# A change to a kernel

A Trainium2 kernel in raw Bass. Each change is traced through the code before it is run; then its result is given, and at the end why.

## The inputs

From the reference program:

~~~python
D_MODEL = 1024
BATCH = 1
SEQ = 256
DEPTH = 1
MEM_LEN = 256
EPS = 1e-6
S5_WIDTH = 512
S5_GROUP = 16
S5_GROUPS = S5_WIDTH // S5_GROUP
S5_STATE = 64
SGU_WIDTH = 1024
SGU_HEADS = 8
SGU_HEAD_DIM = SGU_WIDTH // SGU_HEADS
CHUNK = 128
XATTN_HEADS = 4
XATTN_HEAD_DIM = D_MODEL // XATTN_HEADS
D_FF = ((8 * D_MODEL // 3 + 255) // 256) * 256
OFF_U = S5_WIDTH
OFF_V = OFF_U + SGU_WIDTH
OFF_GA = OFF_V + SGU_WIDTH
OFF_GB = OFF_GA + D_MODEL
IN_COLS = OFF_GB + D_MODEL
DEPTH_2 = 2
GRID_W = 64
CTX_LEN = 256
HEAD_DIM = 64
BRANCH_WIDTH = D_MODEL // 2
FOURIER_GROUP_DIM = 64
FOURIER_GROUPS = BRANCH_WIDTH // FOURIER_GROUP_DIM
CONV_WIDTH = BRANCH_WIDTH
CONV_KERNEL = 31
GQA_Q_HEADS = BRANCH_WIDTH // HEAD_DIM
GQA_GROUP = 4
GQA_KV_HEADS = GQA_Q_HEADS // GQA_GROUP
DIFF_QK_DIM = HEAD_DIM
DIFF_V_DIM = 2 * HEAD_DIM
DIFF_HEADS = BRANCH_WIDTH // DIFF_V_DIM
N_BRANCH = 4
FFN_HIDDEN = -(-8 * D_MODEL // (3 * 256)) * 256
ROPE_BASE = 10000.0
Q_BLOCK = 128
LN_EPS = 1e-5
def setup_inputs(seed=0):
    out = dict(first_inputs(seed))
    for name, value in second_inputs(seed + 1).items():
        if name != "x":
            out[name + "_2"] = value
    return out
def setup_inputs(seed=0):
    import zlib
    import numpy as np
    out = dict(_drawn_inputs(seed))
    spreads = {}
    factors = {'mix_norm_g': 4.762,
     's5_lam_re': 8.0,
     's5_lam_im': 3.506,
     's5_log_step': 3.547,
     's5_b_re': 4.925,
     's5_b_im': 4.935,
     's5_c_re': 4.946,
     's5_c_im': 4.872,
     'sgu_ln_g': 8.0,
     'sgu_ln_b': 8.0,
     'sgu_bias': 7.574,
     'xattn_norm_g': 8.0,
     'mem_norm_g': 8.0,
     'ffn_norm_g': 3.892,
     'norm_mix_2': 8.0,
     'conv_b_2': 8.0,
     'conv_ln_g_2': 8.0,
     'conv_ln_b_2': 8.0,
     'q_norm_2': 8.0,
     'k_norm_2': 8.0,
     'lam_q1_2': 4.222,
     'lam_k1_2': 3.076,
     'lam_q2_2': 3.802,
     'lam_k2_2': 5.47,
     'diff_norm_2': 8.0,
     'norm_ffn_2': 6.851,
     'final_norm_2': 2.904}
    for name, (base, spread) in spreads.items():
        noise = np.random.default_rng([zlib.crc32(name.encode()), seed]).standard_normal(out[name].shape)
        drawn = base * np.exp(spread * noise) if base else spread * noise
        out[name] = __import__('jax').numpy.asarray(drawn.astype(out[name].dtype))
    for name, factor in factors.items():
        out[name] = (out[name] * factor).astype(out[name].dtype)
    return out
~~~

## The kernel

This version passes the check below. Parts that the changes do not touch are left out, as marked.

~~~python
from contextlib import ExitStack
import concourse.bass as bass
from concourse import mybir
import numpy as np
F32 = mybir.dt.float32
F32R = mybir.dt.float32r
ALU = mybir.AluOpType
ACT = mybir.ActivationFunctionType
AX = mybir.AxisListType
P = 128
T = 256
D = 1024
DC = D // P
# ... lines 14 to 17 left out
GROUPS, STATE, CH = 32, 64, 16
TILES = 2 * GROUPS // 2
# ... lines 20 to 24 left out
HEAD = 64
# ... lines 26 to 33 left out
ADA_GROUPS = 6
# ... lines 35 to 37 left out
    for name, rows in (("mix_norm_g", 8), ("mem_norm_g", 8), ("xattn_norm_g", 8), ("ffn_norm_g", 8),
                       ("final_norm_g", 8), ("norm_mix_2", 16), ("norm_ffn_2", 16), ("final_norm_2", 8),
                       ("c_2", 8), ("c_ctx_2", 8), ("s5_d", 4), ("conv_b_2", 8), ("conv_ln_g_2", 8),
                       ("conv_ln_b_2", 8)):
# ... lines 42 to 79 left out
class Unit:
    def __init__(self, first, turn=0):
        self.first, self.turn = first, turn
    def plus(self, k):
        return Unit(self.first + k, self.turn)
    def count(self, k=0):
        return self.first + 4 * self.turn + k
    def quarter(self):
        at = self.first + (ADA_UNITS if self.first >= BEFORE_ADA else 0)
        return at // 4 + 1 + self.turn
def build(nc, t, out, consts):
    ctx = ExitStack()
    with ctx:
        def sb(name, shape, dt=F32):
            return ctx.enter_context(nc.sbuf_tensor(name, shape, dt))
        def sem(name):
# ... lines 96 to 101 stand in the diff
        hx = sb("hx", [P, DC, T])
        hc = sb("hc", [P, DC, T])
        kv = sb("kv", [P, 5632])
        ident = sb("ident", [P, P])
# ... lines 106 to 110 left out
        dup = sb("dup", [P, 2, P])
# ... lines 112 to 114 left out
        masks = sb("masks", [P, 4])
# ... lines 116 to 121 left out
        flat = sb("flat", [P, 2])
# ... lines 123 to 125 left out
        rstd = sb("rstd", [P, T])
        m = sb("m", [P, DC, T])
        gate = sb("gate", [P, DC, T])
        over = ExitStack()
# ... lines 130 to 132 left out
        over = ExitStack()
# ... lines 134 to 140 left out
        over = ExitStack()
        with over:
            s5w = over.enter_context(nc.sbuf_tensor("s5w", [P, 11264], F32))
# ... lines 144 to 157 left out
        mem_kT = kv[:, 0:2048].rearrange("p (c t) -> p c t", c=DC)
        mem_v = kv[:, 2048:4096].rearrange("p (a n) -> p a n", a=2)
# ... lines 160 to 171 left out
        def store_of(key):
# ... lines 173 to 175 left out
            return exps, [work_r[:, at[x]:at[x] + n].rearrange("p (c q) -> p c q", q=T) for x in ("turned", "turned_rest")]
        def s5a(i):
            return s5w[:, 1024 * i:1024 * (i + 1)]
# ... lines 179 to 186 stand in the diff
        hi_s = s5w[:, 10752:11264].rearrange("p (n k) -> p n k", n=TILES)
        lo_c = kv[:, 4096:4608].rearrange("p (n k) -> p n k", n=TILES)
        lo_s = kv[:, 4608:5120].rearrange("p (n k) -> p n k", n=TILES)
        s5c = kv[:, 5120:5280].rearrange("p (i n) -> p i n", i=5)
        pw = kv[:, 5280:5472].rearrange("p (i n) -> p i n", i=6)
        xaT, xaR, yT = hc[:, 0:4, :], hc[:, 4:8, :], hc[:, 4:8, :]
        braw = s5w[:, 0:1024].rearrange("p (i n c) -> p i n c", i=2, n=TILES)
        bbar = s5w[:, 1024:2048].rearrange("p (i n c) -> p i n c", i=2, n=TILES)
# ... lines 195 to 201 stand in the diff
        score_bank = (M[:, 0, :], M[:, 1, :], L[:, 0, :])
        turned_bank = (M[:, 2, :], L[:, 1, :])
        head_bank = (L[:, 2, :], M[:, 3, :])
        landed = [sem(f"landed{i}") for i in range(RAW)]
        high_ready, rest_ready, unit_done, ada_done = sem("high_ready"), sem("rest_ready"), sem("unit_done"), sem("ada_done")
        bank_free = [sem(f"bank_free{i}") for i in range(4)]
        consts_in, params_in, s5_in, tokens_in = sem("consts_in"), sem("params_in"), sem("s5_in"), sem("tokens_in")
        rows_in, sgu_in, dft_in, lam_in = sem("rows_in"), sem("sgu_in"), sem("dft_in"), sem("lam_in")
        flats_set, dve_step, act_step, pool_step = sem("flats_set"), sem("dve_step"), sem("act_step"), sem("pool_step")
        turned, turned_out = sem("turned"), sem("turned_out")
        sq_ready, sum_ready, ms_ready, root_ready, scaled, n_high_ready, n_ready = [
            sem(x) for x in ("sq_ready", "sum_ready", "ms_ready", "root_ready", "scaled", "n_high_ready", "n_ready")]
        ada_row, ada_rows_in, mod_ready = sem("ada_row"), sem("ada_rows_in"), sem("mod_ready")
# ... lines 215 to 222 stand in the diff
            sem(x) for x in ("zv_ready", "zu_ready", "ln_sum", "ln_sq", "ln_root", "ln_ready", "sgu_mm", "sgu_out", "m_split")]
        h_ready, q_ready, k_ready, v_ready, scores, neg_max, expd, probs, probs_T, probs_T_high, attended, o_ready = [
            sem(x) for x in ("h_ready", "q_ready", "k_ready", "v_ready", "scores", "neg_max", "expd", "probs",
                             "probs_T", "probs_T_high", "attended", "o_ready")]
        probs_T_rest, op_high, op_rest = sem("probs_T_rest"), sem("op_high"), sem("op_rest")
        up_act, hid_ready = sem("up_act"), sem("hid_ready")
        z_ready, four1, four1c, four2 = sem("z_ready"), sem("four1"), sem("four1c"), sem("four2")
        conv_a, conv_sig, conv_step, conv_st, conv_stc, conv_root, conv_n, conv_pool = [
            sem(x) for x in ("conv_a", "conv_sig", "conv_step", "conv_st", "conv_stc", "conv_root", "conv_n", "conv_pool")]
        qk_raw, qk_sq, qk_sum, qk_ms, qk_root, qk_n, qk_rot, dq_raw, d_rot, kd_dup, kd_dupc = [
            sem(x) for x in ("qk_raw", "qk_sq", "qk_sum", "qk_ms", "qk_root", "qk_n", "qk_rot", "dq_raw", "d_rot",
                             "kd_dup", "kd_dupc")]
        on_sq, on_sum, on_ms, on_root = sem("on_sq"), sem("on_sum"), sem("on_ms"), sem("on_root")
# ... lines 236 to 238 left out
        def col(name, c, n=1):
            return cols[:, COLS[name] + c:COLS[name] + c + n]
# ... lines 241 to 258 left out
        def split_rest(dve, u):
            dve.wait_ge(high_ready, u.count(1))
            if u.first >= 2:
                dve.wait_ge(unit_done, u.count(-1))
            nc.vector.tensor_tensor(w_rest[:, u.first % 2, :], raw[:, u.first % 4, :],
                                    w_high[:, u.first % 4, :].bitcast(F32), ALU.subtract).then_inc(rest_ready, 1)
# ... lines 265 to 272 left out
        @block.sync
        def _(sp):
            for k, (name, dst) in enumerate((("ident", ident), ("dft64", dft64), ("swap", swap),
                                             ("pair_ones", pair_ones), ("masks", masks))):
                sp.dma_start(dst[:, :], consts[name]).then_inc(consts_in, 16)
            sp.dma_start(dup[:, :, :], consts["dup"].rearrange("p (a k) -> p a k", a=2)).then_inc(consts_in, 16)
            sp.dma_start(gate[:, :, :].rearrange("p a t -> p (a t)").rearrange("p (a n) -> p a n", a=2),
                         t["mem"][0].rearrange("(a p) n -> p a n", p=P)).then_inc(tokens_in, 16)
            def rows_of(ap):
                return ap.rearrange("l (r k) -> (l r) k", k=P) if len(ap.shape) == 2 else ap.rearrange("(r k) -> r k", k=P)
            at = 0
            flat_m = m[:, :, :].rearrange("p a t -> p (a t)")
            for name in COLS:
                src = rows_of(t[name])
                sp.dma_start(flat_m[at:at + src.shape[0], 0:P], src).then_inc(params_in, 16)
                at += src.shape[0]
            sp.dma_start(flat_m[0:2, P:2 * P], t["diff_norm_2"]).then_inc(params_in, 16)
            for k, name in enumerate(("q_norm_2", "k_norm_2")):
                for h in range(2):
                    sp.dma_start(flat_m[2 + 2 * k:4 + 2 * k, P + h * HEAD:P + (h + 1) * HEAD], t[name]).then_inc(params_in, 16)
# ... lines 293 to 319 left out
            def load_ffn(name, gate_w, up_w, down_w):
                gv, uv = (w.rearrange("(k p) n -> p k n", p=P) for w in (gate_w, up_w))
                def one(u, j, k):
                    half = (j - (k % 2)) * 128 if isinstance(j, int) else (u.turn * 512 + (k // 2) * 256)
# ... lines 324 to 400 left out
        def evacuated(eng, name):
            for b in range(4):
                eng.wait_ge(bank_free[b], after(name, b))
# ... lines 404 to 444 left out
        Q_AT = {"mem": (0, 512), "gqa": (3200, 256), "diff": (4480, 256)}
        def split_of(key, what, h):
# ... lines 447 to 449 left out
            if what == "q":
                q0, qw = Q_AT[kind]
# ... lines 452 to 473 left out
        def s5_tile(b):
            return 4 * (b % 4) + (16 if b < 4 else 0)
        @block.gpsimd
        def _(pool):
            n = [0]
            def link(ins):
                n[0] += 1
                ins.then_inc(pool_step, 1)
                pool.wait_ge(pool_step, n[0])
# ... lines 483 to 517 left out
                    link(nc.gpsimd.tensor_tensor(pw[:, 1, :], pw[:, 4, :], pw[:, 4, :], ALU.add))
# ... lines 519 to 525 stand in the diff
                    return x.unsqueeze(3).to_broadcast((P, 4, 16, 16))
                def low(x):
                    return x.unsqueeze(2).to_broadcast((P, 4, 16, 16))
                c4, s4 = (x[b % 2].rearrange("p r (a t) -> p r a t", a=16) for x in (tab_c, tab_s))
                one = rstd[:, :].rearrange("p (a t) -> p a t", a=16)
                link(nc.gpsimd.tensor_tensor(c4, up(hc_), low(lc_), ALU.mult))
                link(nc.gpsimd.tensor_tensor(s4, up(hs_), low(ls_), ALU.mult))
                link(nc.gpsimd.tensor_tensor(c4, c4, s4, ALU.subtract))
                link(nc.gpsimd.tensor_tensor(s4, up(hs_), low(lc_), ALU.mult))
                for r in range(4):
                    link(nc.gpsimd.tensor_tensor(one, hc_[:, r, :].unsqueeze(2).to_broadcast((P, 16, 16)),
# ... lines 537 to 549 stand in the diff
                pool.wait_ge(conv_step, CONV_STEPS * nf + HC)
                if nf == 0:
                    pool.sem_inc(conv_pool, 1)
                with pool.Fori(1, TAPS) as k:
                    for i in range(mine):
                        c, at = DVE_CHUNKS + i, base + (k - 1) * mine * 2 + 2 * i
                        pool.wait_ge(conv_pool, at)
                        nc.gpsimd.tensor_tensor(tmp, conv_in[:, c, bass.ds(k, T)],
                                                tapc[:, l, bass.ds(4 * k + c, 1)].to_broadcast((P, T)), ALU.mult).then_inc(conv_pool, 1)
                        pool.wait_ge(conv_pool, at + 1)
                        nc.gpsimd.tensor_tensor(acc[:, c, :], acc[:, c, :], tmp, ALU.add).then_inc(conv_pool, 1)
            for key in TASKS:
                if kind_of(key) == "gqa":
                    taps(FULL_OF[key[:2]], 0 if key[1] == "0" else 1)
                for at in range(-1, len(TASKS[key])):
                    for what, h, _, done in SPLITS[key, at]:
                        src = operand(key, what, h)
# ... lines 567 to 570 left out
        def _(pe):
# ... lines 572 to 594 left out
            def cols_linear(name, before={}):
                def one(u, j, k):
                    if isinstance(j, int) and j in before:
# ... lines 598 to 605 stand in the diff
                        for c in range(DC):
                            ins = product(L[:, k % 4, a * T:(a + 1) * T], wh[:, c, :], wr[:, c, :],
                                          n_high[:, c, a * P:(a + 1) * P], n_rest[:, c, a * P:(a + 1) * P],
                                          c == 0, c == DC - 1, weights_move=True)
                    ins.then_inc(unit_done, 1)
                each_unit(pe, name, one)
# ... lines 612 to 649 left out
            def norm(k):
                pe.wait_ge(sq_ready, k + 1)
                for c in range(DC):
                    ins = mm(M[:, 0, 0:T], ones[:, :], m[:, c, :], start=c == 0, stop=c == DC - 1)
                ins.then_inc(sum_ready, 1)
            def attention(key, before, parts_of, values_of):
# ... lines 656 to 694 left out
                        values(tasks[i - 1])
                values(tasks[-1])
                pe.wait_ge(expd, tasks[-1]["g"] + 1)
                pe.wait_ge(o_ready, NHEADS[key] - 1)
            pe.wait_ge(consts_in, 16 * 6)
            pe.wait_ge(params_in, 16 * (len(COLS) + 1 + 4 + 2 * LAYERS))
            flat_m = m[:, :, :].rearrange("p a t -> p (a t)")
            nc.tensor.transpose(M[:, 0, 0:NVEC], flat_m[0:NVEC, 0:P], ident[0:NVEC, 0:NVEC])
            nc.tensor.transpose(M[:, 0, P:P + 6], flat_m[0:6, P:2 * P], ident[0:6, 0:6])
            for l in range(LAYERS):
                nc.tensor.transpose(M[:, 1, l * P:l * P + TAPS * HC], flat_m[0:TAPS * HC, (2 + l) * P:(3 + l) * P],
                                    ident[0:TAPS * HC, 0:TAPS * HC])
                ins = nc.tensor.transpose(M[:, 1, 256 + l * 48:256 + (l + 1) * 48], flat_m[0:48, 1024 + l * P:1024 + (l + 1) * P],
                                          ident[0:48, 0:48])
            ins.then_inc(turned, 1)
            pe.wait_ge(turned_out, 4)
# ... lines 711 to 718 stand in the diff
            cols_linear("xa")
            def modulation(half):
                grp = half // 2
                if half == 0:
                    pe.wait_ge(silu_ready, 1)
                    pe.wait_ge(bank_free[0], after("xa", 0))
                    pe.wait_ge(bank_free[1], after("xa", 1))
                if half % 2 == 0 and grp >= 2:
                    pe.wait_ge(ada_row, grp - 1)
                for a in range(4 * half, 4 * half + 4):
                    v, kc = BEFORE_ADA + a, a % 8
                    pe.wait_ge(landed[v % 4], 16 * (v // 4 + 1))
                    for q in range(4):
# ... lines 732 to 766 stand in the diff
                        ins = mm(M[:, r, i * T:(i + 1) * T], BT[32 * r:32 * r + 32, i, 4 * d + c, :], x, start=True, stop=True)
# ... lines 768 to 786 stand in the diff
                ins = nc.tensor.transpose(M[:, 0, l * P:l * P + 96], ada_rows[:, l, :], ident[0:96, 0:96])
            ins.then_inc(turned, 1)
            pe.wait_ge(s5_yout, 8)
            pe.wait_ge(ada_row, ADA_GROUPS)
# ... lines 791 to 796 left out
            ins.then_inc(turned, 1)
            pe.wait_ge(ln_ready, 2)
            pe.wait_ge(turned_out, 4 + 8 + 1)
            for h in range(SGU_HEADS):
                for a in range(2):
                    dst = M[:, h // 2, h % 2 * T + a * P:h % 2 * T + (a + 1) * P]
# ... lines 803 to 840 left out
            for num, (p, l, s) in enumerate(PASSES):
# ... lines 842 to 877 left out
                def swap_halves(src, n, bank):
                    for c in range(n):
                        ins = mm(M[:, bank + c // 2, c % 2 * T:(c % 2 + 1) * T], swap[:, :], src[:, c, :], start=True, stop=True)
                    ins.then_inc(qk_rot, 1)
                def double_k():
                    if rx is not None:
                        pe.wait_ge(d_rot, 3 * rx + 1)
                    pe.wait_ge(qk_n, num + 1)
                    for h in range(2):
                        ins = mm(M[:, 2, h * T:(h + 1) * T], dup[:, h, :], qk[:, HC, :], start=True, stop=True)
                    ins.then_inc(kd_dup, 1)
                def swap_qk():
# ... lines 890 to 955 left out
            for b in range(4):
                a, half = b // 2, b % 2
# ... lines 958 to 961 left out
        def _(act):
            A = nc.scalar.activation
            rows2 = gate[:, :, :].rearrange("p a t -> p (a t)").rearrange("p (a n) -> p a n", a=2)
            def start_units(first):
                for k in range(3):
                    split_high(act, Unit(first + k))
            def linear(name, one, beside={}):
                def step(u, j, k):
                    ahead_high(act, u, last_of(name))
                    if one is not None:
                        act.wait_ge(unit_done, u.count(1))
                        ins = one(j, k, u)
                        if ins is not None:
                            ins.then_inc(bank_free[k % 4], 1)
                    if isinstance(j, int) and j in beside:
                        beside[j]()
                each_unit(act, name, step)
# ... lines 979 to 986 stand in the diff
                    act.wait_ge(mod_ready, 1)
                A(m[:, :, :], h[:, :, :], ACT.Square).then_inc(sq_ready, 1)
                act.wait_ge(ms_ready, k + 1)
                A(rstd[:, :], rstd[:, :], ACT.Sqrt).then_inc(root_ready, 1)
                if split:
                    for c in range(DC):
                        act.wait_ge(scaled, SCALED[k] + c + 1)
                        A(n_high[:, c, :], m[:, c, :], ACT.Identity, bias=shift(c)).then_inc(n_high_ready, 1)
            def attention(key):
# ... lines 996 to 998 left out
                def split(at):
                    for what, h, x, _ in SPLITS[key, at]:
# ... lines 1001 to 1004 left out
                        src = operand(key, what, h)
# ... lines 1006 to 1028 left out
            act.wait_ge(turned_out, 4)
            for i, name in enumerate(("c_2", "c_ctx_2")):
                ins = A(silu_c[:, :, i], col(name, 0, DC), ACT.Silu)
            ins.then_inc(silu_ready, 1)
            act.wait_ge(lam_dot, 2 * LAYERS)
# ... lines 1034 to 1055 stand in the diff
                if grp:
                    act.wait_ge(ada_rows_in, 16 * 8 * grp)
                flat_rope = rope[:, :, :].rearrange("p a t -> p (a t)")
                for q in range(4):
                    ins = A(flat_rope[32 * q:32 * q + 2, :], L[32 * q:32 * q + 2, grp % 2, :], ACT.Copy)
                    ins.then_inc(act_step, 1)
                act.wait_ge(act_step, 4 * (grp + 1))
                act.sem_inc(ada_row, 1)
                for q in range(4):
# ... lines 1065 to 1075 stand in the diff
            start_units(BEFORE_ADA)
            act.wait_ge(s5_yout, 8)
            act.dma_start(sgu_raw, t["sgu_w"][0].rearrange("h t s -> t h s")).then_inc(sgu_in, 16)
            act.dma_start(sgu_b, t["sgu_bias"][0].rearrange("(o h) t -> o (h t)", o=1)).then_inc(sgu_in, 16)
            lnv = m[:, :, :].rearrange("p a t -> p (a t)").rearrange("p (a n) -> p a n", a=2)
            act.dma_start(lnv[:, 0, :], t["sgu_ln_g"].partition_broadcast(P)).then_inc(sgu_in, 16)
            act.dma_start(lnv[:, 1, :], t["sgu_ln_b"].partition_broadcast(P)).then_inc(sgu_in, 16)
            act.wait_ge(s5_yout, 8)
# ... lines 1084 to 1086 left out
            act.wait_ge(turned, 1 + 4 * 2 + 8 + 1 + 1)
            A(sgu_wt.rearrange("p h t -> p (h t)"), M[:, 2:4, :].rearrange("p a n -> p (a n)"), ACT.Copy).then_inc(turned_out, 1)
# ... lines 1089 to 1122 left out
            def feed_forward(pre, k, h, shift):
                norm(k, h, shift)
                base = FC // 2 * HID_OF[pre]
                def one(j, k2, u):
# ... lines 1127 to 1160 left out
            for num, (p, l, s) in enumerate(PASSES):
# ... lines 1162 to 1197 left out
                if full:
                    out_to(p + "dq", dq, scale=HEAD ** -0.5,
                           beside={0: fourier_out, 1: squares})
                beside = {1: roots} if full else {}
# ... lines 1202 to 1263 left out
        def _(dve):
            V = nc.vector
            n = [0]
            def link(ins):
                n[0] += 1
                ins.then_inc(dve_step, 1)
                dve.wait_ge(dve_step, n[0])
            def linear(name, one=None, beside={}):
                def step(u, j, k):
                    ahead_rest(dve, u, last_of(name))
                    if one is not None:
                        dve.wait_ge(unit_done, u.count(1))
                        one(j, k, u)
                    if isinstance(j, int) and j in beside:
                        beside[j]()
                each_unit(dve, name, step)
            def norm(k, h, gain, shift, split=True, dst=None):
                dve.wait_ge(sum_ready, k + 1)
                V.tensor_scalar(rstd[:, :], M[:, 0, 0:T], 1.0 / D, EPS, ALU.mult, ALU.add).then_inc(ms_ready, 1)
                dve.wait_ge(root_ready, k + 1)
                link(V.reciprocal(rstd[:, :], rstd[:, :]))
                for c in range(DC):
                    V.scalar_tensor_tensor(m[:, c, :] if dst is None else dst[:, c, :], h[:, c, :], gain(c), rstd[:, :],
                                           ALU.mult, ALU.mult).then_inc(scaled, 1)
                if split:
                    for c in range(DC):
                        dve.wait_ge(n_high_ready, NHIGH[k] + c + 1)
                        ins = V.scalar_tensor_tensor(n_rest[:, c, :], m[:, c, :], shift(c), n_high[:, c, :].bitcast(F32),
                                                     ALU.add, ALU.subtract)
                    ins.then_inc(n_ready, 1)
            def turn_out(h, base):
                for b in range(4):
                    dve.wait_ge(turned, base + b + 1)
                    ins = V.tensor_copy(h[:, 2 * b:2 * b + 2, :].rearrange("p a t -> p (a t)"), M[:, b, :])
                    n[0] += 1
                    ins.then_inc(dve_step, 1)
                dve.wait_ge(dve_step, n[0])
                dve.sem_inc(h_ready, 1)
# ... lines 1302 to 1304 left out
            def add_to_h(name, h, gain):
                def one(j, k, u):
# ... lines 1307 to 1329 left out
            def attention(key, out_of, negl=None):
# ... lines 1331 to 1350 left out
                def turned_rest(x):
                    dve.wait_ge(probs_T_high, x["group"] + 1)
                    at = slice(x["qt"] * P, (x["qt"] + 1) * P)
                    V.tensor_tensor(tr[:, 0:nk // P, at], turned_bank[x["group"] % 2][:, 0:nk].rearrange("p (c q) -> p c q", q=P),
                                    th[:, 0:nk // P, at].bitcast(F32), ALU.subtract).then_inc(probs_T_rest, 1)
# ... lines 1356 to 1360 left out
                for i, x in enumerate(tasks):
# ... lines 1362 to 1365 left out
                        negative_max(tasks[i + 2])
                    if i and tasks[i - 1]["whole"]:
                        turned_rest(tasks[i - 1])
                turned_rest(tasks[-1])
                head_out(tasks[-1])
            dve.wait_ge(consts_in, 16 * 6)
            dve.wait_ge(turned, 1)
            V.tensor_copy(cols[:, :], M[:, 0, 0:NVEC]).then_inc(turned_out, 1)
            V.tensor_copy(cols2[:, :], M[:, 0, P:P + 6]).then_inc(turned_out, 1)
            V.tensor_copy(tapc[:, :, :], M[:, 1, 0:2 * P].rearrange("p (l k) -> p l k", l=2)[:, :, 0:TAPS * HC]).then_inc(turned_out, 1)
            V.tensor_copy(b_ada[:, :, :], M[:, 1, 256:352].rearrange("p (l k) -> p l k", l=2)).then_inc(turned_out, 1)
# ... lines 1377 to 1383 left out
            for l in range(LAYERS):
                link(V.tensor_tensor(lam[:, l, 4:5], lam[:, l, 3:4], lam[:, l, 2:3], ALU.subtract))
# ... lines 1386 to 1401 stand in the diff
                sl = slice(g * STATE, (g + 1) * STATE)
                for i in range(2):
                    link(V.tensor_scalar(rows[:, 3 + i, sl], rows[:, i, sl], rows[:, 2, g:g + 1], None, ALU.mult))
# ... lines 1405 to 1408 left out
            link(V.tensor_scalar(R(5), R(5), -big, None, ALU.add))
            link(V.scalar_tensor_tensor(R(6), R(5), -C1, R(4), ALU.mult, ALU.add))
# ... lines 1411 to 1416 stand in the diff
            link(V.scalar_tensor_tensor(R(6), R(10), 2.0, R(5), ALU.mult, ALU.mult))
# ... lines 1418 to 1432 left out
            link(V.tensor_tensor(R(9), R(6), R(0), ALU.mult))
# ... lines 1434 to 1489 stand in the diff
                    V.tensor_copy(yT[:, c, :], res[:, ::-1]).then_inc(s5_yout, 1)
                else:
# ... lines 1492 to 1497 stand in the diff
                    link(V.tensor_tensor(mod[:, l, s * 48:(s + 1) * 48], M[:, 0, l * P + s * 48:l * P + (s + 1) * 48], b_ada[:, l, :], ALU.add))
# ... lines 1499 to 1503 left out
            dve.sem_inc(mod_ready, 1)
# ... lines 1505 to 1548 left out
            one = lambda c: flat[:, 1:2]
# ... lines 1550 to 1756 left out
def shape_constants():
# ... lines 1758 to 1766 left out
    half = HEAD // 2
# ... lines 1768 to 1776 left out
    dup = np.concatenate([(i == j % HEAD) * 1.0, (i == HEAD + j % HEAD) * 1.0], 1)
    even = (np.arange(P) // CH) % 2 == 0
    masks = np.stack([even * 1.0, ~even * 1.0, even * -1.0, ~even * -1.0], 1)
    out = dict(ident=np.eye(P), dft64=dft64, dft256=dft256, rope=rope, swap=swap, dup=dup, pair_ones=same64 * 1.0, masks=masks)
    return {k: np.ascontiguousarray(v).astype(f) for k, v in out.items()}
def kernel(**inputs):
# ... lines 1783 to 1785 left out
    arrays, t, consts = {}, {}, {}
# ... lines 1787 to 1790 left out
    for name, a in shape_constants().items():
        arrays[f"const_{name}"] = a
        consts[name] = nc.dram_tensor(f"const_{name}", a.shape, mybir.dt.from_np(a.dtype), kind="ExternalInput").ap()
# ... lines 1794 to 1797 left out
~~~

## The check

Each version is built for the chip and then run in the instruction-level simulator with its race detector on. The run must end, and the outputs must be finite and agree with the reference within bounds. A version can fail by a data race, a semaphore race, a deadlock, NaN or inf, wrong values, a read of memory that it has not written, or a refusal by the build. The simulator fills memory that was never written with NaN and refuses most reads of bytes that still belong to an earlier tile. The race detector takes semaphore waits and drains, with what follows from them, as order. Queue order serves between TensorE's matmuls and transposes, except in the row-tile case below; on another engine it does not order a compute instruction's write after an earlier compute instruction's read, whatever the distance. It also counts as data races, when nothing orders them, two engines on one PSUM bank and 32-partition quadrant, reads included; two matmuls from different row tiles of one tiling mode into one bank and quadrant; and two Pool instructions in which different Q7 cores both read or both write the same 16 partitions, the cores being counted from each operand's start partition. A wait on an engine's compute instruction covers its earlier compute instructions. Most reads of SBUF or PSUM bytes last written under another tensor's name are refused, padding included.

## Change 1, to the kernel above

~~~diff
--- before.py
+++ after.py
@@ -96,6 +96,9 @@
             return ctx.enter_context(nc.semaphore(name))
         raw = sb("raw", [P, RAW, UNIT])
         w_high = sb("w_high", [P, RAW, UNIT], F32R)
+        over = ExitStack()
+        with over:
+            s5z = over.enter_context(nc.sbuf_tensor("s5z", [P, 4096], F32))
         w_rest = sb("w_rest", [P, REST, UNIT], F32R)
         n_high = sb("n_high", [P, DC, T], F32R)
         n_rest = sb("n_rest", [P, DC, T], F32R)
@@ -179,8 +182,9 @@
         q4 = "p (r t) -> p r t"
         tab_c = [s5a(0).rearrange(q4, r=4), s5a(2).rearrange(q4, r=4)]
         tab_s = [s5a(1).rearrange(q4, r=4), s5a(3).rearrange(q4, r=4)]
-        z1, z2, z3, z4 = (m[:, 0:4, :], m[:, 4:8, :], gate[:, 0:4, :], gate[:, 4:8, :])
-        z5, z6 = s5a(4).rearrange(q4, r=4), s5a(5).rearrange(q4, r=4)
+        zset = [(m[:, 0:4, :], gate[:, 0:4, :], s5a(4).rearrange(q4, r=4), s5a(5).rearrange(q4, r=4)),
+                [s5z[:, 1024 * i:1024 * (i + 1)].rearrange(q4, r=4) for i in range(4)]]
+        z_re, z_im = m[:, 4:8, :], gate[:, 4:8, :]
         BT = s5w[:, 6144:8192].rearrange("p (i n k) -> p i n k", i=2, n=8)
         CT = s5w[:, 8192:10240].rearrange("p (i n k) -> p i n k", i=2, n=8)
         hi_c = s5w[:, 10240:10752].rearrange("p (n k) -> p n k", n=TILES)
@@ -195,7 +199,7 @@
         btmp = s5w[:, 2048:2560].rearrange("p (n c) -> p n c", n=TILES)
         craw = s5w[:, 3072:4096].rearrange("p (i n k) -> p i n k", i=2, n=8)
         bblk = m[:, :, :].rearrange("p a t -> p (a t)").rearrange("p (i n g c) -> p i n g c", i=2, n=TILES, g=2)
-        cblk = gate[:, :, :].rearrange("p a t -> p (a t)").rearrange("p (i n g k) -> p i n g k", i=2, n=8, g=2)
+        cblk = hx[:, :, :].rearrange("p a t -> p (a t)").rearrange("p (i n g k) -> p i n g k", i=2, n=8, g=2)
         rows = s5w[0:TILES, 4096:4096 + 16 * P].rearrange("p (i k) -> p i k", i=16)
         L = ctx.enter_context(nc.psum_tensor("L", [P, 4, 512], F32))
         M = ctx.enter_context(nc.psum_tensor("M", [P, 4, 512], F32))
@@ -215,8 +219,8 @@
         silu_ready = sem("silu_ready")
         s5_act_in, s5_act, s5_coef_rows, s5_coef, s5_blk, s5_pow, s5_tab = [
             sem(x) for x in ("s5_act_in", "s5_act", "s5_coef_rows", "s5_coef", "s5_blk", "s5_pow", "s5_tab")]
-        s5_bt, s5_bu, s5_rot, s5_sum, s5_w, s5_y, s5_yout, xa_ready = [
-            sem(x) for x in ("s5_bt", "s5_bu", "s5_rot", "s5_sum", "s5_w", "s5_y", "s5_yout", "xa_ready")]
+        s5_bt, s5_bu, s5_rot, s5_scan, s5_w, s5_y, s5_yout, xa_ready = [
+            sem(x) for x in ("s5_bt", "s5_bu", "s5_rot", "s5_scan", "s5_w", "s5_y", "s5_yout", "xa_ready")]
         gelu_y, branch_ready, glu_sig, gate_ready, merged = [
             sem(x) for x in ("gelu_y", "branch_ready", "glu_sig", "gate_ready", "merged")]
         zv_ready, zu_ready, ln_sum, ln_sq, ln_root, ln_ready, sgu_mm, sgu_out, m_split = [
@@ -519,7 +523,7 @@
             pool.wait_ge(s5_blk, 8)
             def make_table(b):
                 if b >= 2:
-                    pool.wait_ge(s5_w, b - 1)
+                    pool.wait_ge(s5_w, 4 * (b - 1))
                 tile = s5_tile(b)
                 hc_, hs_, lc_, ls_ = (x[:, tile:tile + 4, :] for x in (hi_c, hi_s, lo_c, lo_s))
                 def up(x):
@@ -537,13 +541,8 @@
                                                  ls_[:, r, :].unsqueeze(1).to_broadcast((P, 16, 16)), ALU.mult))
                     link(nc.gpsimd.tensor_tensor(s4[:, r], s4[:, r], one, ALU.add))
                 pool.sem_inc(s5_tab, 1)
-            make_table(0)
             for b in range(8):
-                if b + 1 < 8:
-                    make_table(b + 1)
-                pool.wait_ge(s5_rot, b + 1)
-                nc.gpsimd.tensor_tensor(z1, z1, z2, ALU.add).then_inc(s5_sum, 1)
-                nc.gpsimd.tensor_tensor(z3, z3, z4, ALU.subtract).then_inc(s5_sum, 1)
+                make_table(b)
             def taps(nf, l):
                 mine, tmp = HC - DVE_CHUNKS, rstd[:, :]
                 base = nf * (TAPS - 1) * mine * 2 + 1
@@ -598,8 +597,10 @@
                         before[j]()
                     cols_unit(u, k, name, n_high, n_rest)
                 each_unit(pe, name, one)
-            def rows_linear(name):
+            def rows_linear(name, before={}):
                 def one(u, j, k):
+                    if j in before:
+                        before[j]()
                     begin(u, [(k % 4, uses(name, k, u.turn))])
                     wh, wr = parts(u, DC)
                     for a in range(2):
@@ -711,8 +712,30 @@
             turn_tokens(0, rows2)
             norm(0)
             pe.wait_ge(n_ready, 1)
+            def coefficients_back():
+                for i in range(5):
+                    ins = nc.tensor.transpose(M[:, 0, i * TILES:(i + 1) * TILES], rows[:, 11 + i, :], ident[0:TILES, 0:TILES])
+                ins.then_inc(s5_bt, 1)
+            def turn_blocks(q0):
+                pe.wait_ge(s5_blk, 8)
+                for q in range(q0, q0 + 4):
+                    if q >= 4:
+                        pe.wait_ge(turned_out, 4 + q - 4 + 1)
+                    else:
+                        pe.wait_ge(s5_coef, 1)
+                    for k in range(4):
+                        i, nblk = (4 * q + k) % 16 // 8, (4 * q + k) % 8
+                        if q < 4:
+                            src = bblk[:, i, 4 * nblk:4 * nblk + 4, :, :].rearrange("p n g c -> p (n g c)")
+                        else:
+                            src = cblk[:, i, nblk, :, :].rearrange("p g k -> p (g k)")
+                        ins = nc.tensor.transpose(M[:, q % 4, k * P:(k + 1) * P], src, ident[:, :])
+                    ins.then_inc(turned, 1)
+            pe.wait_ge(s5_coef_rows, 1)
+            coefficients_back()
             cols_linear("mem_k")
-            rows_linear("mem_v")
+            rows_linear("mem_v", before={1: lambda: turn_blocks(0), 3: lambda: turn_blocks(4)})
+            pe.wait_ge(turned_out, 4 + 8)
             turn_tokens(1, rows2)
             norm(1)
             pe.wait_ge(n_ready, 2)
@@ -732,35 +755,13 @@
                         ins = mm(L[32 * q:32 * q + 2, grp % 2, :], silu_c[:, kc, :], raw[:, v % 4, q * 512:(q + 1) * 512],
                                  start=kc == 0, stop=kc == 7, skip_group_check=True)
                     ins.then_inc(ada_done, 1)
-            modulation(0)
-            modulation(1)
-            pe.wait_ge(s5_coef_rows, 1)
-            for i in range(5):
-                ins = nc.tensor.transpose(M[:, 0, i * TILES:(i + 1) * TILES], rows[:, 11 + i, :], ident[0:TILES, 0:TILES])
-            ins.then_inc(s5_bt, 1)
-            modulation(2)
-            modulation(3)
-            pe.wait_ge(s5_blk, 8)
-            for q in range(8):
-                if q >= 4:
-                    pe.wait_ge(turned_out, 4 + q - 4 + 1)
-                else:
-                    pe.wait_ge(s5_coef, 1)
-                for k in range(4):
-                    i, nblk = (4 * q + k) % 16 // 8, (4 * q + k) % 8
-                    if q < 4:
-                        src = bblk[:, i, 4 * nblk:4 * nblk + 4, :, :].rearrange("p n g c -> p (n g c)")
-                    else:
-                        src = cblk[:, i, nblk, :, :].rearrange("p g k -> p (g k)")
-                    ins = nc.tensor.transpose(M[:, q % 4, k * P:(k + 1) * P], src, ident[:, :])
-                ins.then_inc(turned, 1)
             def s5_in_product(b):
                 d, c = (1 if b < 4 else 0), b % 4
                 pe.wait_ge(xa_ready, 1)
                 if b == 0:
                     pe.wait_ge(turned_out, 4 + 8)
                 else:
-                    pe.wait_ge(s5_rot, b)
+                    pe.wait_ge(s5_rot, 4 * b)
                 for r in range(4):
                     x = (xaR if d else xaT)[32 * r:32 * r + 32, c, :]
                     for i in range(2):
@@ -768,19 +769,24 @@
                 ins.then_inc(s5_bu, 1)
             def s5_out_product(b):
                 d, c = (1 if b < 4 else 0), b % 4
-                pe.wait_ge(s5_w, b + 1)
+                pe.wait_ge(s5_w, 4 * (b + 1))
                 if b == 0:
                     evacuated(pe, "xa")
                 if b >= 2:
                     pe.wait_ge(s5_yout, b - 1)
                 for r in range(4):
-                    for k, (i, z) in enumerate(((0, z1), (0, z3), (1, z5), (1, z6))):
+                    for k, (i, z) in enumerate(zip((0, 0, 1, 1), zset[b % 2])):
                         ins = mm(L[32 * r:32 * r + 32, 2 + b % 2, 0:T], CT[:, i, 4 * d + c, 32 * r:32 * r + 32], z[:, r, :],
                                  start=k == 0, stop=k == 3, skip_group_check=True)
                 ins.then_inc(s5_y, 1)
-            for b in range(8):
-                s5_in_product(b)
-                modulation(4 + b)
+            s5_in_product(0)
+            half = 0
+            for b, upto in enumerate((2, 3, 5, 7, 8, 10, 12, 12)):
+                while half < upto:
+                    modulation(half)
+                    half += 1
+                if b < 7:
+                    s5_in_product(b + 1)
                 s5_out_product(b)
             pe.wait_ge(ada_rows_in, 16 * 8 * ADA_GROUPS)
             for l in range(LAYERS):
@@ -979,8 +985,9 @@
             def out_to(name, dst, func=ACT.Copy, scale=1.0, beside={}):
                 linear(name, lambda j, k, u: A(dst[:, 2 * j:2 * j + 2, :].rearrange("p a t -> p (a t)"), L[:, k % 4, :], func,
                                                scale=scale), beside)
-            def rows_to(name, dst, func=ACT.Copy):
-                linear(name, lambda j, k, u: A(dst[:, :, j * T:(j + 1) * T], L[:, k % 4, :].rearrange("p (a n) -> p a n", a=2), func))
+            def rows_to(name, dst, func=ACT.Copy, beside={}):
+                linear(name, lambda j, k, u: A(dst[:, :, j * T:(j + 1) * T], L[:, k % 4, :].rearrange("p (a n) -> p a n", a=2), func),
+                       beside)
             def norm(k, h, shift, split=True):
                 act.wait_ge(h_ready, NORM_H[k])
                 if split and k >= 5:
@@ -1034,22 +1041,23 @@
             for l in range(LAYERS):
                 ins = A(lam[:, l, 2:4], lam[:, l, 0:2], ACT.Exp)
             ins.then_inc(lam_exp, 1)
-            start_units(0)
-            norm(0, hc, lambda c: flat[:, 0:1])
-            out_to("mem_k", mem_kT)
-            rows_to("mem_v", mem_v)
-            norm(1, hx, lambda c: flat[:, 0:1])
-            out_to("xa", xaT)
             act.wait_ge(s5_in, 16 * 7)
             A(rows[:, 2, 0:2], rows[:, 2, 0:2], ACT.Exp).then_inc(s5_act, 1)
             act.wait_ge(s5_act_in, 1)
             A(rows[:, 8, :], rows[:, 7, :], ACT.Sin).then_inc(s5_act, 1)
             A(rows[:, 9, :], rows[:, 7, :], ACT.Sin, scale=0.5).then_inc(s5_act, 1)
             A(rows[:, 10, :], rows[:, 3, :], ACT.Tanh, scale=0.5).then_inc(s5_act, 1)
+            start_units(0)
+            norm(0, hc, lambda c: flat[:, 0:1])
+            out_to("mem_k", mem_kT)
             flatB = s5w[:, 6144:10240].rearrange("p (q k) -> p q k", q=8)
-            def turned_block(q):
-                act.wait_ge(turned, 1 + 8 + q + 1)
-                A(flatB[:, q, :], M[:, q % 4, :], ACT.Copy).then_inc(turned_out, 1)
+            def turned_blocks(q0):
+                for q in range(q0, q0 + 4):
+                    act.wait_ge(turned, 1 + 4 + q + 1)
+                    A(flatB[:, q, :], M[:, q % 4, :], ACT.Copy).then_inc(turned_out, 1)
+            rows_to("mem_v", mem_v, beside={1: lambda: turned_blocks(0), 3: lambda: turned_blocks(4)})
+            norm(1, hx, lambda c: flat[:, 0:1])
+            out_to("xa", xaT)
             def ada_out(grp):
                 l, g = grp // 3, grp % 3
                 act.wait_ge(ada_done, 8 * (grp + 1))
@@ -1065,11 +1073,7 @@
                     for s in range(2):
                         at = s * 48 + g * 16 + q * 4
                         act.dma_start(ada_rows[at:at + 4, l, :], flat_rope[32 * q + s:32 * q + s + 1, :]).then_inc(ada_rows_in, 16)
-            ada_out(0)
-            ada_out(1)
-            for q in range(8):
-                turned_block(q)
-            for grp in range(2, ADA_GROUPS):
+            for grp in range(ADA_GROUPS):
                 ada_out(grp)
             act.wait_ge(ada_rows_in, 16 * 8 * ADA_GROUPS)
             act.dma_start(rope[:, :, :], consts["rope"].rearrange("p (a t) -> p a t", a=2)).then_inc(consts_in, 16)
@@ -1386,16 +1390,6 @@
                 link(V.tensor_scalar(lam[:, l, 5:6], lam[:, l, 4:5], -LAM_INIT[l], None, ALU.add))
                 link(V.tensor_scalar(lam[:, l, 6:7], cols2[:, l:l + 1], 1.0 - LAM_INIT[l], None, ALU.mult))
                 link(V.tensor_scalar(lam[:, l, 7:8], cols2[:, 2 + l:3 + l], HEAD ** -0.5, None, ALU.mult))
-            turn_out(hc, 1)
-            split_rest(dve, Unit(0))
-            norm(0, hc, lambda c: col("mem_norm_g", c), lambda c: flat[:, 0:1])
-            linear("mem_k")
-            linear("mem_v")
-            turn_out(hx, 5)
-            norm(1, hx, lambda c: col("mix_norm_g", c), lambda c: flat[:, 0:1])
-            linear("xa")
-            evacuated(dve, "xa")
-            V.tensor_copy(xaR, xaT[:, :, ::-1]).then_inc(xa_ready, 1)
             R = lambda i: rows[:, i, :]
             dve.wait_ge(s5_act, 1)
             for g in range(2):
@@ -1411,6 +1405,8 @@
             link(V.scalar_tensor_tensor(R(7), R(5), -C2, R(6), ALU.mult, ALU.add))
             link(V.scalar_tensor_tensor(R(6), R(5), -C3, R(7), ALU.mult, ALU.add))
             V.tensor_scalar(R(7), R(6), 3.1415925, -3.1415925, ALU.min, ALU.max).then_inc(s5_act_in, 1)
+            turn_out(hc, 1)
+            split_rest(dve, Unit(0))
             dve.wait_ge(s5_act, 4)
             link(V.tensor_scalar(R(5), R(10), -1.0, 1.0, ALU.mult, ALU.add))
             link(V.reciprocal(R(5), R(5)))
@@ -1434,56 +1430,37 @@
             link(V.tensor_tensor(R(10), R(5), R(1), ALU.mult))
             link(V.tensor_tensor(R(9), R(9), R(10), ALU.subtract))
             V.tensor_tensor(R(15), R(9), R(7), ALU.mult).then_inc(s5_coef_rows, 1)
+            norm(0, hc, lambda c: col("mem_norm_g", c), lambda c: flat[:, 0:1])
             dve.wait_ge(s5_bt, 1)
             V.tensor_copy(s5c, M[:, 0, 0:5 * TILES].rearrange("p (i n) -> p i n", i=5)).then_inc(s5_coef, 1)
             dve.wait_ge(s5_coef, 1)
             cr, ci = (s5c[:, 3 + i, :].unsqueeze(2).to_broadcast((P, TILES, CH)) for i in range(2))
-            for i, (x, y, op) in enumerate((((cr, 0), (ci, 1), ALU.subtract), ((cr, 1), (ci, 0), ALU.add))):
+            def bbar_part(i):
+                x, y, op = (((cr, 0), (ci, 1), ALU.subtract), ((cr, 1), (ci, 0), ALU.add))[i]
                 link(V.tensor_tensor(bbar[:, i], braw[:, x[1]], x[0], ALU.mult))
                 link(V.tensor_tensor(btmp, braw[:, y[1]], y[0], ALU.mult))
                 link(V.tensor_tensor(bbar[:, i], bbar[:, i], btmp, op))
-            dve.wait_ge(n_ready, 2)
-            link(V.memset(bblk[0:STATE, :, :, 1, :], 0.0))
-            link(V.memset(bblk[STATE:P, :, :, 0, :], 0.0))
-            for i in range(2):
-                V.tensor_copy(bblk[0:STATE, i, :, 0, :], bbar[0:STATE, i]).then_inc(s5_blk, 1)
-                V.tensor_copy(bblk[STATE:P, i, :, 1, :], bbar[STATE:P, i]).then_inc(s5_blk, 1)
-                for g in range(2):
-                    V.tensor_scalar(cblk[:, i, :, g, :], craw[:, i, :, :], masks[:, 2 * i + g:2 * i + g + 1], None,
-                                    ALU.mult).then_inc(s5_blk, 1)
+            def zero_blocks():
+                dve.wait_ge(n_ready, 1)
+                link(V.memset(bblk[0:STATE, :, :, 1, :], 0.0))
+                link(V.memset(bblk[STATE:P, :, :, 0, :], 0.0))
+            def fill_blocks():
+                for i in range(2):
+                    V.tensor_copy(bblk[0:STATE, i, :, 0, :], bbar[0:STATE, i]).then_inc(s5_blk, 1)
+                    V.tensor_copy(bblk[STATE:P, i, :, 1, :], bbar[STATE:P, i]).then_inc(s5_blk, 1)
+                    for g in range(2):
+                        V.tensor_scalar(cblk[:, i, :, g, :], craw[:, i, :, :], masks[:, 2 * i + g:2 * i + g + 1], None,
+                                        ALU.mult).then_inc(s5_blk, 1)
+            linear("mem_k", beside={0: lambda: bbar_part(0), 1: lambda: bbar_part(1), 2: zero_blocks, 3: fill_blocks})
+            linear("mem_v")
+            turn_out(hx, 5 + 8)
+            norm(1, hx, lambda c: col("mix_norm_g", c), lambda c: flat[:, 0:1])
+            linear("xa")
+            evacuated(dve, "xa")
+            V.tensor_copy(xaR, xaT[:, :, ::-1]).then_inc(xa_ready, 1)
             dve.wait_ge(turned_out, 4 + 8)
-            def rotate_in(b):
-                dve.wait_ge(s5_tab, b + 1)
-                dve.wait_ge(s5_bu, b + 1)
-                if b:
-                    dve.wait_ge(s5_y, b)
-                c_, s_ = tab_c[b % 2], tab_s[b % 2]
-                re, im = M[:, :, 0:T], M[:, :, T:2 * T]
-                V.tensor_tensor(z1, c_, re, ALU.mult).then_inc(dve_step, 1)
-                V.tensor_tensor(z2, s_, im, ALU.mult).then_inc(dve_step, 1)
-                V.tensor_tensor(z3, c_, im, ALU.mult).then_inc(dve_step, 1)
-                V.tensor_tensor(z4, s_, re, ALU.mult).then_inc(dve_step, 1)
-                n[0] += 4
-                dve.wait_ge(dve_step, n[0])
-                dve.sem_inc(s5_rot, 1)
-            for b in range(8):
-                d, c, tile = (1 if b < 4 else 0), b % 4, s5_tile(b)
-                rotate_in(b)
-                for half, (src, dst) in enumerate(((z1, z2), (z3, z4))):
-                    dve.wait_ge(s5_sum, 2 * b + 2)
-                    for r in range(4):
-                        V.tensor_tensor_scan(dst[:, r, :], s5c[:, 0, tile + r:tile + r + 1].to_broadcast((P, T)), src[:, r, :],
-                                             0.0, ALU.mult, ALU.add).then_inc(dve_step, 1)
-                        n[0] += 1
-                dve.wait_ge(dve_step, n[0])
-                c_, s_ = tab_c[b % 2], tab_s[b % 2]
-                V.tensor_tensor(z1, c_, z2, ALU.mult).then_inc(dve_step, 1)
-                V.scalar_tensor_tensor(z3, s_, -1.0, z4, ALU.mult, ALU.mult).then_inc(dve_step, 1)
-                V.tensor_tensor(z5, s_, z2, ALU.mult).then_inc(dve_step, 1)
-                V.tensor_tensor(z6, c_, z4, ALU.mult).then_inc(dve_step, 1)
-                n[0] += 4
-                dve.wait_ge(dve_step, n[0])
-                dve.sem_inc(s5_w, 1)
+            def s5_result(b):
+                d, c = (1 if b < 4 else 0), b % 4
                 dve.wait_ge(s5_y, b + 1)
                 res = L[:, 2 + b % 2, 0:T]
                 if d:
@@ -1492,6 +1469,35 @@
                     link(V.tensor_tensor(yT[:, c, :], yT[:, c, :], res, ALU.add))
                     V.scalar_tensor_tensor(yT[:, c, :], xaT[:, c, :], col("s5_d", c), yT[:, c, :], ALU.mult,
                                            ALU.add).then_inc(s5_yout, 1)
+            for b in range(8):
+                tile = s5_tile(b)
+                a0, a1, a2, a3 = zset[b % 2]
+                dve.wait_ge(s5_tab, b + 1)
+                dve.wait_ge(s5_bu, b + 1)
+                c_, s_ = tab_c[b % 2], tab_s[b % 2]
+                re, im = M[:, :, 0:T], M[:, :, T:2 * T]
+                V.tensor_tensor(a0, c_, re, ALU.mult).then_inc(s5_rot, 1)
+                V.tensor_tensor(z_re, s_, im, ALU.mult).then_inc(s5_rot, 1)
+                V.tensor_tensor(a1, c_, im, ALU.mult).then_inc(s5_rot, 1)
+                V.tensor_tensor(z_im, s_, re, ALU.mult).then_inc(s5_rot, 1)
+                for x, z, op in ((a0, z_re, ALU.add), (a1, z_im, ALU.subtract)):
+                    dve.wait_ge(s5_rot, 4 * b + 4)
+                    V.tensor_tensor(x, x, z, op).then_inc(dve_step, 1)
+                n[0] += 2
+                for i, (src, dst) in enumerate(((a0, z_re), (a1, z_im))):
+                    dve.wait_ge(dve_step, n[0])
+                    for r in range(4):
+                        V.tensor_tensor_scan(dst[:, r, :], s5c[:, 0, tile + r:tile + r + 1].to_broadcast((P, T)), src[:, r, :],
+                                             0.0, ALU.mult, ALU.add).then_inc(s5_scan, 1)
+                dve.wait_ge(s5_scan, 8 * b + 8)
+                V.tensor_tensor(a0, c_, z_re, ALU.mult).then_inc(s5_w, 1)
+                V.scalar_tensor_tensor(a1, s_, -1.0, z_im, ALU.mult, ALU.mult).then_inc(s5_w, 1)
+                V.tensor_tensor(a2, s_, z_re, ALU.mult).then_inc(s5_w, 1)
+                V.tensor_tensor(a3, c_, z_im, ALU.mult).then_inc(s5_w, 1)
+                if b:
+                    s5_result(b - 1)
+                dve.wait_ge(s5_w, 4 * b + 4)
+            s5_result(7)
             dve.wait_ge(turned, 1 + 8 + 8 + 1)
             for l in range(LAYERS):
                 for s in range(2):
~~~

### Trace

1. Hunks in order.
 - `s5z`, [P, 4096] F32, is allocated in an ExitStack that closes before `w_rest` is allocated.
 - `z1`..`z6` become `zset[0]` (halves of m and gate, s5a(4), s5a(5)), `zset[1]` (s5z), `z_re` and `z_im`.
 - `cblk` moves from gate to hx.
 - `s5_sum` goes and `s5_scan` arrives.
 - Pool: `make_table` waits `s5_w` at `4 * (b - 1)`; the additions move off Pool, which now only builds tables.
 - PE: `rows_linear` takes `before`; the coefficient and block transposes move before and into mem_k/mem_v; the S5 loop is staggered against modulation.
 - ACT: S5 activations precede `start_units(0)`; block copies go inside mem_v; ada_out is a plain loop.
 - DVE: S5 coefficients come before norm(0), blocks inside mem_k, tokens use base `5 + 8`, and the S5 loop is rewritten.

2. `s5z`: does it share bytes with `w_rest` harmfully? `w_rest[:, u.first % 2, :]` and `raw[:, v % 4, q * 512:(q + 1) * 512]` give two slots of at least 2048 floats, so `w_rest` covers the 16 KiB. DVE writes `zset[1]` first at b = 1, after `evacuated(dve, "xa")`, which follows ACT's evacuations and so the xa matmuls on PE. Modulation reads `raw`, not `w_rest`. Each s5z element is written at a0..a3 before the PE reads it. `s5_result(7)` waits `s5_y` 8 before DVE proceeds. Closed for the printed lines.

3. `cblk` in hx holds 2·8·2·64 = 2048 floats, exactly hx. `fill_blocks` writes it, PE turns it in `turn_blocks(4)`, and `turn_out(hx, 5 + 8)` overwrites it. Turned counts: 1 for parameters, 4 for tokens, 8 for blocks = 13, so the base of 13 makes the first wait 14. That comes after all block transposes on the in-order PE. Closed.

4. M banks. `coefficients_back` writes M bank 0 after `n_ready` 1, which follows DVE's read of the norm sum. DVE copies it on `s5_bt` and increments `s5_coef`; `turn_blocks(0)` waits for that. Quarter q = 4 waits `turned_out` 5, q = 7 waits 8. Before `turn_tokens(1, rows2)` the PE waits 12. ACT waits `1 + 4 + q + 1`: 6 for q = 0 and 13 for q = 7. Counts agree.

5. Can the early stage deadlock? ACT waits `s5_in`, gives `s5_act` 1, and waits `s5_act_in`; DVE gives that before `turn_out(hc, 1)`. ACT then reaches `s5_act` 4 and `start_units(0)`, which feeds `split_rest(dve, Unit(0))`. In mem_v, PE at j = 1 needs `s5_blk` 8, given in DVE's mem_k step j = 3. ACT copies quarters 0..3 after unit j = 1, before PE needs them at j = 3. No cycle appears; the S5 loads are left out.

6. DVE blocks in m. `zero_blocks` waits `n_ready` 1, so norm(0)'s reads of m by PE, ACT and DVE are over. The memsets are linked before the copies. `s5_blk` receives 2·(2 + 2) = 8. The eighth increment also covers the reads of braw, bbar and craw, which `make_table` overwrites in s5a(0) to s5a(3). Closed for those buffers.

7. `make_table` has another scratch: `one = rstd[:, :].rearrange("p (a t) -> p a t", a=16)`, 256 floats, all of rstd. Pool writes it in every r trip and reads it in `s4[:, r], one, ALU.add`. What now separates this from norm(1), which uses rstd on DVE and ACT?
 Previously DVE ran norm(1) and then `dve.wait_ge(n_ready, 2)` before the `s5_blk` increments, so Pool's `pool.wait_ge(s5_blk, 8)` implied that norm(1) was over.
 Now `fill_blocks` runs in mem_k at j = 3 and its wait is `n_ready` 1. The DVE order is: mem_k with `s5_blk` reaching 8, mem_v, `turn_out(hx, 13)`, norm(1).

8. Run it. Pool passes `s5_blk` 8 and enters `make_table(0)`, then `make_table(1)`; neither meets `if b >= 2`. Each r trip writes and reads rstd. In norm(1), DVE does `V.tensor_scalar(rstd[:, :], M[:, 0, 0:T], ...)`, ACT does `A(rstd[:, :], rstd[:, :], ACT.Sqrt)`, and DVE does the reciprocal and eight scaled reads.
 Does any norm(1) wait cover Pool? `sum_ready`, `root_ready`, `sq_ready` and `n_high_ready` come from PE, ACT and DVE. Pool's `s5_tab` is waited for only in the later S5 loop, after norm(1). Does any Pool wait cover norm(1)? For b = 0 and 1 the printed waits are `s5_blk` and Pool's own `pool_step`. For b = 2 the wait `s5_w` 4 does follow norm(1), but the first two tables do not need it.
 So Pool's rstd accesses and norm(1)'s are unordered both ways. The Trainium skill's architecture page says that engines run in parallel and synchronize only through semaphores, and that unsynced access to the same memory is a hazard.

9. Could the left-out Pool lines before `s5_blk` hold a wait on norm(1)? They are not visible, and the old version needed none there, as step 7 shows. Against norm(0) there is order: `s5_coef` and `s5_blk` follow its DVE reads.

10. S5 loop, b = 0: four `s5_rot`, add and subtract after `s5_rot` 4, scans after `dve_step`, products after `s5_scan` 8, then `s5_w` 4. PE's `s5_in_product(1)` waits `s5_rot` 4, so the M banks have been read. At b = 2 `zset[0]` is rewritten after `s5_result(0)` waited `s5_y` 1, at b = 1. At b = 7 the waits are `s5_rot` 32, `s5_scan` 64 and `s5_w` 32. z_re and z_im are rewritten only after the `s5_w` wait. Tables: b = 2 waits `s5_w` 4, the last reads of table set 0. Closed.

11. Modulation: L banks 0 and 1 by `grp % 2`, S5 outputs in L banks 2 and 3; from grp 2 on, `ada_row` guards the reuse. The bounds 2, 3, 5, 7, 8, 10, 12, 12 cover twelve halves. Closed.

12. Weighing. The one fault is rstd, shared by Pool's first two tables and norm(1). It is unordered whatever the timing, so the race detector has grounds to report it; damaged scales in norm(1) would be the later symptom. A hidden Pool wait is the only escape. The forecast is a data race on rstd.

Verdict before the run: it fails with a data race (chance of passing: 6 in 100).

### Result

The version failed with a data race.

~~~text
RaceCondition: Single-core race (core 0)
WRITE(rstd) without proper synchronization with prior op READ(rstd) which is Pool instruction #130, but this WRITE is only synchronized with Pool instructions through #8.
Prior Instruction I-1186 :  PL TensorTensor wait:S[pool_step]>=113 out=[dt.float32@s5w_set+3328:[[11264, 128], [1, 256]]] in=[dt.float32@s5w_set+3328:[[11264, 128], [1, 256]], dt.float32@rstd_set:[[256, 128], [1, 256]]] op=AluOpType.add  update:S[pool_step]++1
Current Instruction I-18976 : DVE TensorScalarPtr wait:S[sum_ready]>=2 out=[dt.float32@rstd_set:[[256, 128], [1, 256]]] in=[dt.float32@M_set:[[2048, 128], [1, 256]], 0.0009765625, 0.000001] op0=AluOpType.mult reverse0=False op1=AluOpType.add reverse1=False apply_transpose=False is_tensor_scalar_addr=False is_scalar_tensor_tensor=False is_tensor_tensor_scan=False negate_second_output=False  update:S[ms_ready]++1
~~~

## Trying a fix

Steps 7 and 8 found it: Pool instruction #130 adds `one` from rstd into `s4` in s5a(3), the second table, while DVE's WRITE after `sum_ready` 2 opens norm(1), synchronized with Pool only through #8. `n_ready` 2 must again precede the tables.

~~~diff
--- before.py
+++ after.py
@@ -522,4 +522,5 @@
                     link(nc.gpsimd.tensor_tensor(pw[:, 1, :], pw[:, 4, :], pw[:, 4, :], ALU.add))
             pool.wait_ge(s5_blk, 8)
+            pool.wait_ge(n_ready, 2)
             def make_table(b):
                 if b >= 2:
~~~

DVE gives `n_ready` 2 after every rstd access of norm(1), ACT's Sqrt included through `root_ready`, so all table scratch work follows it. No cycle appears: norm(1) needs nothing from Pool, and `s5_tab` is first awaited later. Later `n_ready` increments come from DVE after the counted ones. The early blocks, s5z and the rewritten S5 loop stay. The main risk is a fault in the parts that the failed run had not reached, such as reuse of s5z bytes by `w_rest`. Chance of passing: 82 in 100.

The patched version passed the check.

The pass confirms that `pool.wait_ge(n_ready, 2)` ends the race and deadlocks nothing under the check; the patched version was not run on a chip. It cures the fault and gives up the overlap of tables 0 and 1 with norm(1). "`n_ready` 2 must again precede the tables" is too strong: four instructions of table 0, three products and a subtraction, precede the first write of `one`, and another scratch would do. "norm(1) needs nothing from Pool" leaned on left-out lines: norm(1) reads `flat`, whose setting is not printed, and the message has DVE already synchronized with Pool through #8.

## Why change 1 failed

The Trainium skill's architecture overview gives the rule that decides the case: engines run in parallel, and only semaphores order their accesses to shared memory. Before the change these lines were protected indirectly: DVE ran norm(1) and `dve.wait_ge(n_ready, 2)` ahead of the `s5_blk` increments. A chip could be harmed too: a Pool write to `rstd` would corrupt norm(1)'s scales, or norm(1) the table.

The trace in hindsight. The forecast was right, for the real cause. Steps 7 and 8 decided it.

Step 10 has one false statement: "z_re and z_im are rewritten only after the `s5_w` wait". The scans also rewrite them inside each trip, after the `dve_step` wait; its conclusion stands. Step 8 also misnames a source: of `sum_ready`, `root_ready`, `sq_ready` and `n_high_ready`, none comes from DVE, only from PE and ACT; that none comes from Pool still holds. Step 7 misplaces a wait: `n_ready` 1 is awaited in `zero_blocks`, at j = 2, and `fill_blocks` has no wait of its own; that only `n_ready` 1 precedes the `s5_blk` increments still holds. The other counts recompute: `turned` 13 with first wait 14, `s5_blk` 8, `s5_rot` 32, `s5_scan` 64, `s5_w` 32, twelve halves.

Steps 5 and 9 leaned on left-out lines. The failing result settles step 9's doubt: no hidden wait orders the pair. The patched version keeps the s5z overlay, `cblk` in hx and the staggered loop, so those closings hold under the check.

To carry over. When a block that signals another engine moves earlier, list every buffer that engine touches after the signal, borrowed scratch such as `rstd` included, and check that each user the old position put before the signal is still ordered.
